# A change to a kernel

A Trainium2 kernel in Tile. Each change is traced through the code before it is run; then its result is given, and at the end why.

## The inputs

From the reference program:

~~~python
D_MODEL = 2048
BATCH = 1
SEQ = 512
DEPTH = 1
N_MIXERS = 4
N_SWA = (DEPTH + 3) // N_MIXERS
N_RWKV = (DEPTH + 2) // N_MIXERS
N_MLSTM = (DEPTH + 1) // N_MIXERS
N_FOX = DEPTH // N_MIXERS
SWA_HEAD_DIM = 64
SWA_HEADS = D_MODEL // SWA_HEAD_DIM
SWA_KV_HEADS = SWA_HEADS // 8
SWA_GROUP = SWA_HEADS // SWA_KV_HEADS
SWA_WIDTH = SWA_HEADS * SWA_HEAD_DIM
SWA_KV_WIDTH = SWA_KV_HEADS * SWA_HEAD_DIM
SWA_IN = 2 * SWA_WIDTH + 2 * SWA_KV_WIDTH
SWA_WINDOW = 128
SWA_BLOCK = 128
REL_BUCKETS = 32
REL_MAX_DIST = 128
RWKV_HEAD_DIM = 64
RWKV_HEADS = D_MODEL // RWKV_HEAD_DIM
RWKV_DECAY_LORA = 96
RWKV_AAA_LORA = 96
RWKV_N_MIX = 6
MLSTM_HEADS = 8
MLSTM_V_DIM = D_MODEL // MLSTM_HEADS
MLSTM_QK_DIM = MLSTM_V_DIM // 2
MLSTM_QK_WIDTH = MLSTM_HEADS * MLSTM_QK_DIM
MLSTM_V_WIDTH = MLSTM_HEADS * MLSTM_V_DIM
MLSTM_IN = 2 * MLSTM_QK_WIDTH + 3 * MLSTM_V_WIDTH + 2 * MLSTM_HEADS
MLSTM_CHUNK = 128
FOX_HEAD_DIM = 64
FOX_HEADS = D_MODEL // FOX_HEAD_DIM
FOX_BLOCK = 128
def setup_inputs(seed=0):
    out = dict(first_inputs(seed))
    for name, value in second_inputs(seed + 1).items():
        if name != "x":
            out[name + "_2"] = value
    return out
def setup_inputs(seed=0):
    import zlib
    import numpy as np
    out = dict(_drawn_inputs(seed))
    spreads = {}
    factors = {'swa_norm': 4.766,
     'swa_q_gain': 8.0,
     'swa_k_gain': 8.0,
     'swa_sinks': 8.0,
     'attn_norm_w_2': 4.489,
     'diff_subln_w_2': 7.967,
     'mla_q_norm_w_2': 8.0,
     'mla_kv_norm_w_2': 8.0,
     'final_norm_w_2': 2.865}
    for name, (base, spread) in spreads.items():
        noise = np.random.default_rng([zlib.crc32(name.encode()), seed]).standard_normal(out[name].shape)
        drawn = base * np.exp(spread * noise) if base else spread * noise
        out[name] = __import__('jax').numpy.asarray(drawn.astype(out[name].dtype))
    for name, factor in factors.items():
        out[name] = (out[name] * factor).astype(out[name].dtype)
    return out
~~~

## The kernel

This version passes the check below. Parts that the changes do not touch are left out, as marked.

~~~python
from contextlib import ExitStack
import math
import concourse.bass as bass
import concourse.tile as tile
from concourse import mybir
from concourse._compat import with_exitstack
from concourse.masks import make_identity
F32 = mybir.dt.float32
F32R = mybir.dt.float32r
ACTF = mybir.ActivationFunctionType
ALU = mybir.AluOpType
AX = mybir.AxisListType
PSUM = bass.MemoryType.PSUM
DRAM = bass.MemoryType.DRAM
D = 2048
KT = 16
S = 512
NTB = 4
# ... lines 19 to 23 left out
ZROW = 384
LAM0 = 0.8 - 0.6 * math.exp(0.0)
RATE_V, RATE_QK, RATE_G = 0.7, 0.55, 0.5
def f32(ap):
    return ap.bitcast(F32)
@with_exitstack
def mixer_kernel(ctx, tc, x, rel_bias, swa_norm, w_in1, q_gain, k_gain, sinks, w_out1,
                 meta, attn_norm, w_in2, dlam, subln, qnorm, w_uq, kvnorm, w_ukv, w_out2,
                 fnorm, c_hot, c_out, c_rel, c_mask, c_cos, c_sin, out):
    nc = tc.nc
    class Pools:
        def __init__(self):
            self.open = {}
        def __call__(self, name, bufs=1, side=None, space=None):
            kw = dict(name=name, bufs=bufs)
            if side:
                kw["side"] = side
            if space is not None:
                kw["space"] = space
            else:
                kw["reuse_waits"] = "tile"
            cm = tc.tile_pool(**kw)
            p = cm.__enter__()
            self.open[name] = cm
            return p
# ... lines 49 to 55 stand in the diff
    wp = P("w", side="left")
    ps_pj = P("ps_pj", bufs=4, space=PSUM)
    ps_sc = P("ps_sc", bufs=2, space=PSUM)
    ps_tp = P("ps_tp", bufs=2, space=PSUM)
    def pj():
        return ps_pj.tile([128, 512], F32, tag="pj", name="pj")
    def tpt():
        return ps_tp.tile([128, 4, 128], F32, tag="tp", name="tp")
    x = x[0]
    w_in1 = w_in1[0]
    w_out1 = w_out1[0]
    w_in2 = w_in2[0]
    w_uq = w_uq[0]
    w_ukv = w_ukv[0]
    w_out2 = w_out2[0]
    out = out[0]
    ot1_d = dram.tile([KT, 128, S], F32, name="ot1_d")
    ot2_d = dram.tile([KT, 128, S], F32, name="ot2_d")
    x1_d = dram.tile([S, D], F32, name="x1_d")
    bm_d = dram.tile([32, 128 * 385], F32, name="bm_d")
    rs_d = dram.tile([32, 128], F32, name="rs_d")
    def split(h, l, src, scale=None):
        kw = {} if scale is None else {"scale": scale}
        nc.scalar.activation(out=h, in_=src, func=ACTF.Copy, **kw)
        if scale is None:
# ... lines 81 to 91 left out
    class Weights:
# ... lines 93 to 103 left out
        def chunk(self, src, nk, kper, width, ndma=2):
            per = kper * ndma
            base = len(self.units)
            for r in range(0, nk, per):
                n = min(per, nk - r)
                self.raws.append((src, r, n, width))
                for i in range(r, r + n, kper):
                    m = min(kper, nk - i)
                    self.units.append((len(self.raws) - 1, (i - r) * width, m * width))
            return base, kper, width
        def load(self, r):
            src, k0, n, width = self.raws[r]
            raw = wp.tile([128, 1024], F32, tag="raw", name="raw", bufs=RAWB)
            if len(src.shape) == 2:
                nc.sync.dma_start(
                    out=raw[:, :n * width].rearrange("p (k c) -> p k c", c=width),
                    in_=src[k0 * 128:(k0 + n) * 128, :].rearrange("(k p) c -> p k c", p=128))
            else:
                g = src.shape[1]
                for j in range(n):
                    nc.sync.dma_start(
                        out=raw[:, j * width:(j + 1) * width].rearrange("p (g c) -> p g c", g=g),
                        in_=src[(k0 + j) * 128:(k0 + j + 1) * 128])
            self.raw_t[r] = raw
        def high(self, u):
            while self.nu < len(self.units) and self.nu <= u:
                r, o, n = self.units[self.nu]
                while self.nr < len(self.raws) and self.nr <= r + RAWB - 2:
                    self.load(self.nr)
                    self.nr += 1
                h = self.pool.tile([128, 512], F32R, tag="wh", name="wh", bufs=self.wb)
                nc.scalar.activation(out=h[:, :n], in_=self.raw_t[r][:, o:o + n], func=ACTF.Copy)
                self.hl[self.nu] = [h, None]
                self.nu += 1
        def low(self, u):
            while self.nl < len(self.units) and self.nl <= u:
                self.high(self.nl)
                r, o, n = self.units[self.nl]
                h = self.hl[self.nl][0]
                l = self.pool.tile([128, 512], F32R, tag="wl", name="wl", bufs=self.wb)
                nc.vector.tensor_tensor(out=l[:, :n], in0=self.raw_t[r][:, o:o + n], in1=f32(h[:, :n]),
                                        op=ALU.subtract)
                self.hl[self.nl][1] = l
                self.nl += 1
        def get(self, ch, k, kmin=None):
# ... lines 149 to 151 left out
            self.low(u)
            if self.nl < self.nu:
                self.low(min(self.nl, lim))
            else:
                self.high(min(self.nu, lim))
# ... lines 157 to 160 left out
    W = Weights()
    class Flow:
# ... lines 163 to 170 left out
        def defer(self, n, fn):
            self.later.append([n, fn])
        def post(self, fn):
            self.posts.append(fn)
        def run_posts(self):
            while self.posts:
                self.posts.pop(0)()
        def feed(self, pieces):
            self.extra.extend(pieces)
        def run_due(self):
            for d in self.later:
                if d[0] <= 0:
                    self.later.remove(d)
                    self.run_posts()
                    d[1]()
                    return
        def unit(self):
            self.run_posts()
# ... lines 189 to 192 left out
            while self.credit >= 1.0 and self.extra:
# ... lines 194 to 197 left out
        def plan(self, need, units):
            n = 0
            for nd, fn in self.extra:
                if nd == need:
                    break
                n += 1
            self.rate = n / units
        def pump(self):
            need, fn = self.extra.pop(0)
            assert need is None or need in self.done, need
            self.run_posts()
            fn()
        def require(self, tag):
            while tag not in self.done:
                self.pump()
                self.pumped += 1
        def flush_later(self):
            while self.later:
                d = min(self.later, key=lambda d: d[0])
                self.later.remove(d)
                self.run_posts()
                d[1]()
            self.run_posts()
        def flush(self):
            self.flush_later()
            while self.extra:
                self.pump()
            self.flush_later()
    F = Flow()
    def split(h, l, src, scale=None, src_l=None):
        kw = {} if scale is None else {"scale": scale}
        nc.scalar.activation(out=h, in_=src, func=ACTF.Copy, **kw)
        def low():
            if scale is None:
                nc.vector.tensor_tensor(out=l, in0=src, in1=f32(h), op=ALU.subtract)
            else:
                nc.vector.scalar_tensor_tensor(
                    out=l, in0=src, scalar=scale, in1=f32(h), op0=ALU.mult, op1=ALU.subtract)
        F.post(low)
    def k_order(nk, nb):
# ... lines 238 to 242 left out
        return [(k, b, min(k_ for k_, _ in o[i:])) for i, (k, b) in enumerate(o)]
    def proj_n(ch, nk, lhs, outs, evac):
        for k, b, km in k_order(nk, len(outs)):
            wh, wl = W.get(ch, k, km)
# ... lines 247 to 253 left out
    def proj_t(ch, nk, items, keep=False):
        for k, b, km in k_order(nk, len(items)):
            cols, parts, evac = items[b]
            wh, wl = W.get(ch, k, 0 if keep else km)
# ... lines 258 to 269 left out
    c_kv = W.chunk(w_in1[:, 2048:2560], KT, 1, 512)
    c_q = [W.chunk(w_in1[:, g * 512:(g + 1) * 512], KT, 1, 512) for g in range(4)]
    c_g1 = [W.chunk(w_in1[:, 2560 + c * 512:2560 + (c + 1) * 512], KT, 1, 512) for c in range(4)]
    c_o1 = [W.chunk(w_out1[:, c * 512:(c + 1) * 512], KT, 1, 512) for c in range(4)]
    c_cq = W.chunk(w_in2[:, 4096:4608], KT, 1, 512)
    c_ck = W.chunk(w_in2[:, 4608:4928], KT, 1, 320)
    c_pe = W.chunk(uq3[:, :, 128:192], 4, 1, 512)
    c_m, c_dqk, c_dv = {}, {}, {}
    def reg_m(h):
        q = W.chunk(uq3[:, h, 0:128], 4, 4, 128)
        if h % 2 == 0:
            kv = W.chunk(w_ukv[:, h * 256:(h + 2) * 256], 2, 1, 512)
        else:
            kv = W.chunk(w_ukv[:, h * 256:h * 256 + 128], 2, 2, 128)
        c_m[h] = (q, kv)
    def reg_dqk(h):
        c_dqk[h] = W.chunk(a3[:, 0:2, h * 128:(h + 1) * 128], KT, 2, 256)
    def reg_dv(h):
        c_dv[h] = W.chunk(a3[:, 2, h * 128:(h + 1) * 128], KT, 4, 128)
# ... lines 289 to 295 left out
    c_g2 = [W.chunk(w_in2[:, o:o + 512], KT, 1, 512) for o in (4928, 5440, 3072, 3584)]
    wo2 = [w_out2[1024:2048], w_out2[0:1024]]
    c_o2 = [[W.chunk(w_[:, c * 512:(c + 1) * 512], 8, 1, 512) for w_ in wo2] for c in range(4)]
    identr = const.tile([128, 128], F32R, name="identr")
    ident = f32(identr)
    mhalf = const.tile([128, 8], F32, name="mhalf")
    ones2 = const.tile([128, 2], F32, name="ones2")
    gcols = const.tile([128, 39], F32, name="gcols")
    nsink = const.tile([128, 32], F32, name="nsink")
    gkq = const.tile([128, 64], F32, name="gkq")
    rb2 = const.tile([128, LK], F32, name="rb2")
    rstd1 = const.tile([128, NTB], F32, name="rstd1")
    rstd2 = const.tile([128, NTB], F32, name="rstd2")
    mrstd = const.tile([128, 1], F32, name="mrstd")
    nlam = const.tile([128, 1], F32, name="nlam")
    G1, G2, GQ, GKV, GSUB = 0, 16, 32, 36, 38
    xa = P("xa", side="left")
    xh1 = xa.tile([128, KT, S], F32R, tag="h", name="xh1")
    xl1 = xa.tile([128, KT, S], F32R, tag="l", name="xl1")
    bvec = rb2[:32, :384]
    xs = P("xs", side="right")
    def load_x(c, parts=1):
        t = xs.tile([128, NTB, 512], F32, tag="x", name="xcol", bufs=3)
        n = 512 // parts
        for i in range(parts):
            o = c * 512 + i * n
            nc.sync.dma_start(out=t[:, :, i * n:(i + 1) * n],
                              in_=x[:, o:o + n].rearrange("(t p) c -> p t c", p=128))
        return t
    grow = xs.tile([39, 128], F32, name="grow")
    def load_g(r, ap):
        n = ap.shape[1] // 128
# ... lines 328 to 337 stand in the diff
    nc.scalar.activation(out=warm, in_=warm, func=ACTF.Exp)
    eye = xs.tile([128, 128], F32, name="eye")
    make_identity(nc, eye)
# ... lines 341 to 346 stand in the diff
    ss1 = xs.tile([128, NTB, 4], F32, name="ss1")
    def squares(xcol, c, ss, pool, t):
        junk = pool.tile([128, 512], F32, tag="junk", name="junk", bufs=1)
        nc.scalar.activation(out=junk, in_=xcol[:, t, :], func=ACTF.Square,
                             accum_out=ss[:, t, c:c + 1])
    def x_to_t(xcol, c, i, xh, xl, off, gbase, alt=False):
        k = 4 * c + i
        tp = ps_sc.tile([128, 4, 128], F32, tag="sc", name="xtp") if alt else tpt()
        for t in range(NTB):
            nc.tensor.transpose(tp[:, t, :], xcol[:, t, i * 128:(i + 1) * 128], ident)
        split(xh[:, k, off:off + S], xl[:, k, off:off + S],
              tp.rearrange("p t c -> p (t c)"), gcols[:, gbase + k:gbase + k + 1])
    def row_bcast(dst, col, n=128):
        o = ps_sc.tile([128, 512], F32, tag="sc", name="rbps")
        nc.tensor.matmul(o[:, :n], lhsT=col[:n].to_broadcast([n, 128]), rhs=ident[:n, :n],
                         start=True, stop=True)
        nc.scalar.activation(out=dst, in_=o[:, :n], func=ACTF.Copy)
    kv_ps = [pj() for _ in range(NTB)]
    bd = bm_d[0:1, 0:1]
    def misc_a():
        for r, ap in ((16, attn_norm), (32, qnorm), (36, kvnorm), (38, subln)):
            load_g(r, ap)
        srow = xs.tile([128, 32], F32, name="srow")
        nc.sync.dma_start(out=srow, in_=sinks[0].partition_broadcast(128))
        gq_t = xs.tile([128, 64], F32, name="gq_t")
        gk_t = xs.tile([128, 64], F32, name="gk_t")
        nc.sync.dma_start(out=gq_t, in_=q_gain[0].partition_broadcast(128))
        nc.sync.dma_start(out=gk_t, in_=k_gain[0].partition_broadcast(128))
        relt = xs.tile([32, 32], F32, name="relt")
        hot = xs.tile([32, 384], F32, name="hot")
        outm = xs.tile([32, 384], F32, name="outm")
        nc.sync.dma_start(out=relt, in_=rel_bias)
        nc.sync.dma_start(out=hot, in_=c_hot)
        nc.sync.dma_start(out=outm, in_=c_out)
        lrow = xs.tile([128, 256], F32, name="lrow")
        nc.sync.dma_start(out=lrow, in_=dlam[0].rearrange("a b -> (a b)").partition_broadcast(128))
        return srow, gq_t, gk_t, relt, hot, outm, lrow
    def spread(g):
        nc.sync.dma_start(
            out=bass.AP(tensor=bd.tensor, offset=bd.offset + g * 8 * 128 * 385,
                        ap=[[128 * 385, 8], [385, 128], [1, 383]]),
            in_=bvec[8 * g:8 * g + 8, 0:383].unsqueeze(1).to_broadcast([8, 128, 383]))
    def misc_c():
        gps = tpt()
        nc.tensor.transpose(gps[:, 0, :39], grow, ident[:39, :39])
        nc.vector.tensor_copy(out=gcols[:, 16:39], in_=gps[:, 0, 16:39])
    def misc_b(srow, gq_t, gk_t, relt, hot, outm, lrow):
        nc.vector.tensor_scalar(out=nsink, in0=srow, scalar1=-1.0, scalar2=None, op0=ALU.mult)
        nc.vector.scalar_tensor_tensor(out=gkq, in0=gq_t, scalar=-0.125, in1=gk_t,
                                       op0=ALU.mult, op1=ALU.mult)
        bps = ps_sc.tile([128, 512], F32, tag="sc", name="bps")
        nc.tensor.matmul(bps[:32, :384], lhsT=relt, rhs=hot, start=True, stop=True)
        nc.vector.scalar_tensor_tensor(out=bvec, in0=bps[:32, :384], scalar=-1.0, in1=outm,
                                       op0=ALU.mult, op1=ALU.add)
        spread(0)
        ljunk = xs.tile([128, 64], F32, name="ljunk")
        ldot = xs.tile([128, 2], F32, name="ldot")
        for i in range(2):
            nc.vector.tensor_tensor(out=ljunk, in0=lrow[:, i * 128:i * 128 + 64],
                                    in1=lrow[:, i * 128 + 64:i * 128 + 128], op=ALU.mult)
            nc.vector.tensor_reduce(out=ldot[:, i:i + 1], in_=ljunk, axis=AX.X, op=ALU.add)
        nc.scalar.activation(out=ldot, in_=ldot, func=ACTF.Exp)
        nc.vector.tensor_tensor(out=nlam, in0=ldot[:, 1:2], in1=ldot[:, 0:1], op=ALU.subtract)
        nc.vector.tensor_scalar(out=nlam, in0=nlam, scalar1=-LAM0, scalar2=None, op0=ALU.add)
    sq_done = set()
# ... lines 412 to 419 stand in the diff
            mi = misc_a()
        if k == 10:
# ... lines 422 to 433 stand in the diff
                    squares(xc[q // 4], q // 4, ss1, xs, q % 4)
        if k == 13:
            ssr = xs.tile([128, NTB], F32, name="ssr")
            nc.vector.tensor_reduce(out=ssr, in_=ss1, axis=AX.X, op=ALU.add)
            rsqrt_mean(rstd1, ssr, D)
        F.run_posts()
        for b in range(NTB):
            ah = xh1[:, k, b * 128:(b + 1) * 128]
            al = xl1[:, k, b * 128:(b + 1) * 128]
# ... lines 443 to 451 stand in the diff
    vt = [p1.tile([128, 4, 2, 64], F32R, name=f"v{t}") for t in range(NTB)]
    def hstat():
        return p1.tile([128, 8], F32, tag="st", name="st", bufs=4)
    def qn_t():
        return p1.tile([128, 512], F32, tag="qn", name="qn", bufs=4)
    def qs_t():
        return p1.tile([128, 8, 2, 64], F32R, tag="qs", name="qs", bufs=4)
    kn_all = p1.tile([128, 4, 256], F32, tag="p", name="kn_all", bufs=2)
    for t in range(NTB):
        ps = kv_ps[t]
        nc.scalar.activation(out=kn_all[:, t, :], in_=ps[:, 0:256], func=ACTF.Copy, scale=rstd1[:, t:t + 1])
        split(vt[t][:, :, 0, :], vt[t][:, :, 1, :], ps[:, 256:512].rearrange("p (g d) -> p g d", g=4),
              rstd1[:, t:t + 1])
    def k_norm(t):
        kn = kn_all[:, t, :]
        kn3 = kn.rearrange("p (g d) -> p g d", g=4)
        sq = qn_t()
        nc.scalar.activation(out=sq[:, :256], in_=kn, func=ACTF.Square)
        st = hstat()
        nc.vector.tensor_reduce(out=st[:, :4], in_=sq[:, :256].rearrange("p (g d) -> p g d", g=4),
                                axis=AX.X, op=ALU.add)
        rsqrt_mean(st[:, :4], st[:, :4], 64)
        nc.vector.tensor_tensor(out=kn3, in0=kn3, in1=gkq.unsqueeze(1).to_broadcast([128, 4, 64]),
                                op=ALU.mult)
        nc.vector.tensor_tensor(out=kn3, in0=kn3,
# ... lines 477 to 509 left out
    def swa_q(g):
        ps = [pj() for _ in range(NTB)]
# ... lines 512 to 544 left out
        proj_n(c_q[g], KT, lambda k, b: (xh1[:, k, b * 128:(b + 1) * 128],
                                         xl1[:, k, b * 128:(b + 1) * 128]), ps, evac)
    def swa_pieces():
# ... lines 548 to 596 left out
        def s2(n, kb):
# ... lines 598 to 602 left out
            for b in range(4):
                nc.tensor.transpose(tp[:, b, :], st[n]["p"][:, b, kb * 128:(kb + 1) * 128], ident)
# ... lines 605 to 632 left out
        for n in range(N + 2):
# ... lines 634 to 641 left out
            out_p.append((need, first))
            if n >= 2:
                out_p.append((None, lambda n=n: s3(n - 2)))
            if cur:
                out_p.append((None, lambda n=n: s1(n, 1)))
            if prev:
                out_p.append((None, lambda n=n: s2(n - 1, 0)))
            if prev and items[n - 1][1] > 0:
                out_p.append((None, lambda n=n: s2(n - 1, 1)))
# ... lines 651 to 653 left out
    F.rate = 0.6
# ... lines 655 to 657 left out
        swa_q(g)
    def gate_evac(ps, rb, o, c, h, l, pool, wait):
        gs = pool.tile([128, 512], F32, tag="gs", name="gs", bufs=4)
        th = pool.tile([128, 512], F32, tag="th", name="th", bufs=4)
        nc.vector.tensor_tensor(out=gs, in0=ps, in1=rb, op=ALU.mult)
        nc.scalar.activation(out=th, in_=gs, func=ACTF.Tanh, scale=0.5)
        def rest():
            nc.vector.scalar_tensor_tensor(out=gs, in0=th, scalar=1.0, in1=gs, op0=ALU.add, op1=ALU.mult)
            nc.vector.scalar_tensor_tensor(out=gs, in0=o, scalar=c, in1=gs, op0=ALU.mult, op1=ALU.mult)
            split(h, l, gs)
        F.defer(wait, rest)
    og = {}
    def gate1(c):
        ps = [pj() for _ in range(4)]
        def load():
            og["o"] = og["gp"].tile([128, 4, S], F32, tag="oin", name="oin", bufs=2)
            nc.sync.dma_start(out=og["o"], in_=ot1_d[4 * c:4 * c + 4].rearrange("k p c -> p k c"))
        def evac(m):
            if c == 0 and m == 0:
                F.flush()
                P.close("p1")
                og["p"] = P("og1", side="right")
                og["h"] = og["p"].tile([128, KT, S], F32R, name="ogh1")
                og["l"] = og["p"].tile([128, KT, S], F32R, name="ogl1")
                og["gp"] = P("gp1", side="right")
                load()
            k = 4 * c + m
            gate_evac(ps[m], rb2[:, :S], og["o"][:, m, :], 0.5, og["h"][:, k, :], og["l"][:, k, :], og["gp"],
                      7 if c == 0 else 4)
        if c:
            F.defer(20, load)
        proj_t(c_g1[c], KT, [(slice(m * 128, (m + 1) * 128),
                              [(ps[m], lambda k: (xh1[:, k, :], xl1[:, k, :]))],
                              lambda m=m: evac(m)) for m in range(4)])
# ... lines 692 to 697 stand in the diff
    xb = P("xb", side="left")
    xh2 = xb.tile([128, KT, LK], F32R, tag="h", name="xh2")
    xl2 = xb.tile([128, KT, LK], F32R, tag="l", name="xl2")
    XR = {}
    def open_xr():
        F.flush_later()
        P.close("gp1")
        XR["p"] = P("xr", side="right")
        XR["ss"] = XR["p"].tile([128, NTB, 4], F32, name="ss2")
        XR[0] = load_r(0)
        meta_in()
    def load_r(c):
        xr = XR["p"].tile([128, NTB, 512], F32, tag="xr", name="xr", bufs=2)
        nc.sync.dma_start(out=xr, in_=x[:, c * 512:(c + 1) * 512].rearrange("(t p) c -> p t c", p=128))
        return xr
    def meta_in():
        xr_p = XR["p"]
        mt = xr_p.tile([16, D], F32, name="mt")
        nc.sync.dma_start(out=mt, in_=meta)
        mss = xr_p.tile([16, 1], F32, name="mss")
        mjunk = xr_p.tile([16, D], F32, name="mjunk")
        def rest():
            nc.scalar.activation(out=mjunk, in_=mt, func=ACTF.Square, accum_out=mss)
            rsqrt_mean(mrstd[:16], mss, D, rows=16)
            mps = ps_tp.tile([128, KT, 16], F32, tag="tp", name="mps")
            for k in range(KT):
                nc.tensor.transpose(mps[:, k, :], mt[:, k * 128:(k + 1) * 128], ident[:16, :16])
            mg = xr_p.tile([128, KT, 16], F32, name="mg")
            nc.vector.tensor_tensor(
                out=mg, in0=mps, in1=gcols[:, G2:G2 + 16].unsqueeze(2).to_broadcast([128, KT, 16]),
# ... lines 728 to 731 left out
    def out1(c):
        if c:
            XR[c] = load_r(c)
        ps = [pj() for _ in range(NTB)]
        def evac(t):
# ... lines 737 to 739 left out
            if t == NTB - 1:
                for i in range(4):
                    F.defer(4 + 2 * i, lambda i=i: x_to_t(xr, c, i, xh2, xl2, META, G2))
# ... lines 743 to 752 left out
        proj_n(c_o1[c], KT, lambda k, b: (og["h"][:, k, b * 128:(b + 1) * 128],
# ... lines 754 to 760 left out
    def tok(k, b):
        c = slice(META + b * 128, META + (b + 1) * 128)
# ... lines 763 to 768 left out
    def open_b2():
        P.close("xr", "og1")
        ms = P("ms", side="left")
        B2["cqh"] = ms.tile([128, 4, S], F32R, name="cqh")
        B2["cql"] = ms.tile([128, 4, S], F32R, name="cql")
        CW = 2 * LK + 128
        B2["ckh"] = ms.tile([128, CW], F32R, name="ckh")
        B2["ckl"] = ms.tile([128, CW], F32R, name="ckl")
        B2["kph"] = ms.tile([128, LK], F32R, name="kph")
        B2["kpl"] = ms.tile([128, LK], F32R, name="kpl")
        B2["qpt"] = ms.tile([128, 8, S], F32R, name="qpt")
        p2c = P("p2c", side="right")
        lat = P("lat", side="right")
        for nm_, shape, src in (
                ("relm", [128, LK], c_rel), ("mask", [128, LK], c_mask),
                ("cosq", [128, NTB, 32], c_cos[META:, :].rearrange("(t p) c -> p t c", p=128)),
                ("sinq", [128, NTB, 32], c_sin[META:, :].rearrange("(t p) c -> p t c", p=128)),
                ("cosm", [16, 32], c_cos[:META, :]), ("sinm", [16, 32], c_sin[:META, :])):
            t = (p2c if shape[1] == LK else lat).tile(shape, F32, name=nm_)
            nc.sync.dma_start(out=t, in_=src)
            B2[nm_] = t
        B2["rsub"] = p2c.tile([128, 32], F32, name="rsub")
        B2["p2c"] = p2c
        B2["lat"] = lat
    def small(name, n=4, bufs=4):
# ... lines 794 to 799 stand in the diff
            F.flush_later()
            open_b2()
            B2["css"] = small("css", bufs=1)
            B2["cqn"] = B2["lat"].tile([128, NTB, 512], F32, name="cqn")
        css, cqn = B2["css"], B2["cqn"]
        rs = rstd2[:, t:t + 1]
        c1 = css[:, t:t + 1]
        nc.scalar.activation(out=cqn[:, t, :], in_=cq_ps[t], func=ACTF.Copy, scale=rs)
        j = wide()
        nc.scalar.activation(out=j[:, :512], in_=cqn[:, t, :], func=ACTF.Square, accum_out=c1)
        rsqrt_mean(c1, c1, 512)
        nc.vector.tensor_scalar(out=cqn[:, t, :], in0=cqn[:, t, :], scalar1=c1, scalar2=None, op0=ALU.mult)
        if t == NTB - 1:
            for k in range(4):
                def tr(k=k):
                    tp = tpt()
                    for t_ in range(NTB):
                        nc.tensor.transpose(tp[:, t_, :], cqn[:, t_, k * 128:(k + 1) * 128], ident)
                    split(B2["cqh"][:, k, :], B2["cql"][:, k, :], tp.rearrange("p a b -> p (a b)"),
                          gcols[:, GQ + k:GQ + k + 1])
                F.defer(10 + 2 * k, tr)
    proj_n(c_cq, KT, tok, cq_ps, cq_evac)
    ck_ps = [pj() for _ in range(NTB)]
    ck_m = ps_tp.tile([128, 512], F32, tag="tp", name="ck_m")
    def ck_evac(b):
# ... lines 825 to 859 left out
    def ck_tr(k):
# ... lines 861 to 863 left out
        for t in range(NTB):
            nc.tensor.transpose(tp[:, t, :], ckn[:, t, k * 128:(k + 1) * 128], ident)
        c = slice(k * LK + META, (k + 1) * LK)
        split(B2["ckh"][:, c], B2["ckl"][:, c], tp.rearrange("p a b -> p (a b)"), g)
        tp = ps_sc.tile([128, 512], F32, tag="sc", name="cktp")
        nc.tensor.transpose(tp[:, :16], ckn[:16, 4, k * 128:(k + 1) * 128], ident[:16, :16])
        c = slice(k * LK, k * LK + META)
# ... lines 871 to 887 left out
    proj_n(c_ck, KT, tok_m, [p_[:, :320] for p_ in ck_ps + [ck_m]], ck_evac)
    pe_ps = [pj() for _ in range(NTB)]
# ... lines 890 to 930 left out
    def halves(src):
        return [lambda k: src(k, slice(0, HALF)), lambda k: src(k, slice(HALF, LK))]
    def xk(k, c):
        return xh2[:, k, c], xl2[:, k, c]
    def ckx(k, c):
        c = slice(k * LK + c.start, k * LK + c.stop)
        return B2["ckh"][:, c], B2["ckl"][:, c]
    heads = {}
    def mla_proj(h):
# ... lines 940 to 947 left out
        pq = pj()
        proj_t(cq_, 4, [(slice(0, 128), [(pq, lambda k: (B2["cqh"][:, k, :], B2["cql"][:, k, :]))],
                         lambda: split(qh, ql, pq))])
        pk = [pj(), pj()]
        hv = halves(ckx)
        def kev():
            for i in range(2):
                c = slice(i * HALF, (i + 1) * HALF)
                split(kh[:, c], kl[:, c], pk[i][:, :HALF], -1.0)
        proj_t(ckv, 2, [(slice(0, 128), [(pk[i][:, :HALF], hv[i]) for i in range(2)], kev)], keep=h % 2 == 0)
        if h % 2 == 0:
# ... lines 959 to 963 left out
            for b0 in (0, 2, 4):
                pv = pj()
                nb = min(2, 5 - b0)
                for b in range(b0, b0 + nb):
                    o = pv[:, (b - b0) * 256:(b - b0 + 1) * 256].rearrange("p (a c) -> p a c", a=2)
                    for k in range(2):
                        wh, wl = W.get(ckv, k, 0)
                        wh = wh.rearrange("p (a c) -> p a c", a=2)[:, :, 128:]
                        wl = wl.rearrange("p (a c) -> p a c", a=2)[:, :, 128:]
                        if b < 4:
                            ah, al = ckx(k, slice(b * 128, (b + 1) * 128))
                        else:
                            c = slice(2 * LK + 64 * k, 2 * LK + 64 * k + 64)
# ... lines 977 to 988 left out
    def diff_qk(h):
        half = [slice(0, 64), slice(64, 128)]
        pq = pj()
        pk = [pj(), pj()]
# ... lines 993 to 1008 left out
        def kev():
            ks = heads["d", h][2]
            t = wide()
            for i in range(2):
                c = slice(i * HALF, (i + 1) * HALF)
# ... lines 1014 to 1016 left out
        proj_t(c_dqk[h], KT, [
            (slice(0, 128), [(pq, lambda k: xk(k, slice(META, LK)))], qev),
            (slice(128, 256), [(pk[i][:, :HALF], hv[i]) for i in range(2)], kev)])
    def diff_v(h):
        p2 = B2["p2"]
        pk = [pj(), pj()]
        hv = halves(xk)
        def ev():
            t = wide()
            for i in range(2):
                c = slice(i * HALF, (i + 1) * HALF)
# ... lines 1028 to 1033 left out
            def tr():
                tp = tpt()
                for b in range(4):
                    nc.tensor.transpose(tp[:, b, :], t[:, b * 128:(b + 1) * 128], ident)
                split(vh[:, 0:4].rearrange("p a b -> p (a b)"), vl[:, 0:4].rearrange("p a b -> p (a b)"),
                      tp.rearrange("p a b -> p (a b)"))
            def tr2():
                tp = tpt()
                nc.tensor.transpose(tp[:64, 0, :], te, ident)
# ... lines 1043 to 1049 left out
        proj_t(c_dv[h], KT, [(slice(0, 128), [(pk[i][:, :HALF], hv[i]) for i in range(2)], ev)])
# ... lines 1051 to 1054 left out
    def attn_pieces():
# ... lines 1056 to 1058 left out
        def s1(n, comp):
# ... lines 1060 to 1067 left out
            qs = slice(j * 128, (j + 1) * 128)
# ... lines 1069 to 1072 left out
            for pi, (a, b) in enumerate(parts):
                sc = ps_sc.tile([128, 512], F32, tag="sc", name="sc2")
                o = sc[:, :b - a]
                if diff:
                    r = slice(64 * comp, 64 * comp + 64)
# ... lines 1078 to 1093 left out
            st[n]["p"].append(p)
# ... lines 1095 to 1108 left out
        def s2(n):
# ... lines 1110 to 1119 left out
            if j == 0:
                z = slice(col(3, 256), col(3, 384))
# ... lines 1122 to 1125 left out
            for kb in range(j + 1):
                nc.tensor.transpose(tp[:, kb, :], p[:, kb * 128:(kb + 1) * 128], ident)
# ... lines 1128 to 1133 left out
        def s2b(n):
# ... lines 1135 to 1144 left out
            nc.tensor.transpose(tp[:64, 0, :], pe, ident)
            split(hd["pbh"], hd["pbl"], tp[:64, 0, :].rearrange("p (j c) -> p j c", j=4)[:, :, 16:32])
        def s3(kind, h, part):
# ... lines 1148 to 1153 left out
            for kb in ((0, 1), (2, 3))[part]:
                q0 = min(kb, 2) * 128
                c = slice(col(kb, q0), col(kb, S))
# ... lines 1157 to 1183 left out
            F.post(fin)
        out_p = []
        N = len(items)
        for n in range(N + 3):
            cur = items[n] if n < N else None
            prev = items[n - 1] if 1 <= n <= N else None
            old = items[n - 2] if 2 <= n <= N + 1 else None
            older = items[n - 3] if n >= 3 else None
            def first(n=n, cur=cur, prev=prev):
                if cur:
                    s1(n, 0)
                if prev:
                    norm(n - 1)
            out_p.append(((cur[0], cur[1]) if cur else None, first))
            hend = old and old[2] == 3
            if hend:
                out_p.append((None, lambda o=old: s3(o[0], o[1], 0)))
            if cur and cur[0] == "d":
                out_p.append((None, lambda n=n: s1(n, 1)))
            if hend:
                out_p.append((None, lambda o=old: s3(o[0], o[1], 1)))
            if prev:
                out_p.append((None, lambda n=n: s2(n - 1)))
                if prev[2] == 3:
                    out_p.append((None, lambda n=n: s2b(n - 1)))
# ... lines 1209 to 1214 stand in the diff
    diff_qk(0)
    mla_proj(0)
    for h in range(8):
        F.plan(("d", h), 15)
        diff_v(h)
        if h < 7:
            F.plan(("m", h + 1), 34 + 4 + 2 + 3 * (h % 2))
            mla_proj(h + 1)
            diff_qk(h + 1)
    G = {}
    def sub_rows():
        tp = tpt()
        nc.tensor.transpose(tp[:32, 0, :], B2["rsub"], ident)
        rsr = const.tile([32, 128], F32, name="rsr")
        nc.vector.tensor_copy(out=rsr, in_=tp[:32, 0, :])
        nc.sync.dma_start(out=rs_d, in_=rsr)
    def gate2(c):
        ps = [pj() for _ in range(4)]
        def load():
            gp = G["gp"]
            r0 = (4 * c + 8) % 16
            G["o"] = gp.tile([128, 4, S], F32, tag="oin", name="oin2", bufs=2)
            nc.sync.dma_start(out=G["o"], in_=ot2_d[r0:r0 + 4].rearrange("k p c -> p k c"))
            if c >= 2:
                G["r"] = gp.tile([128, 4, S], F32, tag="rsb", name="rsb", bufs=1)
                for m in range(4):
                    src = rs_d[4 * (r0 + m):4 * (r0 + m) + 4, :].rearrange("a b -> (a b)")
                    nc.sync.dma_start(out=G["r"][:, m, :], in_=src.partition_broadcast(128))
                o, r = G["o"], G["r"]
                for m in range(4):
                    F.defer(16 + 3 * m, lambda m=m: nc.vector.tensor_tensor(
                        out=o[:, m, :], in0=o[:, m, :], in1=r[:, m, :], op=ALU.mult))
        def evac(m):
            if c == 0 and m == 0:
                F.flush()
                sub_rows()
                P.close("ms", "p2", "p2c")
                ogp = P("og2", side="right")
                G["h"] = ogp.tile([128, KT, S], F32R, name="ogh2")
                G["l"] = ogp.tile([128, KT, S], F32R, name="ogl2")
                G["sw"] = ogp.tile([128, 1], F32, name="sw")
                nc.vector.tensor_scalar(out=G["sw"], in0=gcols[:, GSUB:GSUB + 1],
                                        scalar1=(1.0 - LAM0) * 0.5, scalar2=None, op0=ALU.mult)
                G["gp"] = P("gp2", side="right")
                load()
            k = 4 * c + m
            row = (k + 8) % 16
            gate_evac(ps[m], rb2[:, META:], G["o"][:, m, :], G["sw"] if row < 8 else 0.5,
                      G["h"][:, k, :], G["l"][:, k, :], G["gp"], 7 if c == 0 else 4)
        if c:
            F.defer(20, load)
        proj_t(c_g2[c], KT, [(slice(m * 128, (m + 1) * 128),
# ... lines 1267 to 1272 stand in the diff
    fin = P("fin", side="left")
    hf = fin.tile([128, NTB, D], F32, name="hf")
    fb = fin.tile([128, D], F32, name="fb")
    ss3 = fin.tile([128, NTB, 5], F32, name="ss3")
    sr3 = fin.tile([128, NTB], F32, name="sr3")
    nc.sync.dma_start(out=fb, in_=fnorm.partition_broadcast(128))
    def open_ring():
        F.flush_later()
        P.close("gp2")
        W.pool, W.wb = P("wr", side="right"), KT
    def out2(c):
        cs = slice(c * 512, (c + 1) * 512)
        def evac(t, o, a, b):
            d = hf[:, t, a:b]
            nc.vector.tensor_tensor(out=d, in0=o, in1=d, op=ALU.add)
            junk = fin.tile([128, 512], F32, tag="junk", name="junk", bufs=2)
            i = c if b - a == 512 else 3 + (a - 1536) // 256
            nc.scalar.activation(out=junk[:, :b - a], in_=d, func=ACTF.Square, accum_out=ss3[:, t, i:i + 1])
            if b == D:
                last(t, 4 if b - a == 512 else 5)
            nc.vector.tensor_tensor(out=d, in0=d, in1=fb[:, a:b], op=ALU.mult)
        def last(t, n):
            s1 = sr3[:, t:t + 1]
            nc.vector.tensor_reduce(out=s1, in_=ss3[:, t, :n], axis=AX.X, op=ALU.add)
            rsqrt_mean(s1, s1, D)
            F.defer(2, lambda: scale(t, s1))
        def scale(t, s1):
            for q in range(4):
                d = hf[:, t, q * 512:(q + 1) * 512]
                if q % 2:
                    nc.scalar.activation(out=d, in_=d, func=ACTF.Copy, scale=s1)
                    nc.sync.dma_start(out=out[t * 128:(t + 1) * 128, (q - 1) * 512:(q + 1) * 512],
                                      in_=hf[:, t, (q - 1) * 512:(q + 1) * 512])
                else:
                    nc.vector.tensor_scalar(out=d, in0=d, scalar1=s1, scalar2=None, op0=ALU.mult)
        def part(o, k, t, km, a, b):
            wh, wl = W.get(c_o2[c][k // 8], k % 8, km - k // 8 * 8)
            wh, wl = wh[:, a:b], wl[:, a:b]
            r = slice(t * 128, (t + 1) * 128)
            ah, al = G["h"][:, k, r], G["l"][:, k, r]
            mm(o, ah, wh, k == 0, False)
            mm(o, ah, wl, False, False)
            mm(o, al, wh, False, k == KT - 1)
            if k == KT - 1:
                evac(t, o, c * 512 + a, c * 512 + b)
            F.unit()
        if c < 3:
            ps = [pj() for _ in range(NTB)]
            for k, t, km in k_order(KT, NTB):
                part(ps[t], k, t, km, 0, 512)
            return
        for t, a, b in [(0, 0, 512), (1, 0, 512), (2, 0, 512), (3, 0, 256), (3, 256, 512)]:
            o = pj()
            for k in range(KT):
                part(o[:, :b - a], k, t, 0, a, b)
    for c in range(4):
        cs = slice(c * 512, (c + 1) * 512)
        nc.sync.dma_start(out=hf[:, :, cs], in_=x1_d[:, cs].rearrange("(t p) c -> p t c", p=128))
    F.defer(14, open_ring)
# ... lines 1332 to 1337 stand in the diff
    f = np.float32
    dist = np.arange(128)
    df = np.maximum(dist, 1).astype(f)
    large = 16 + (np.log(df / f(16)) / f(math.log(8.0)) * f(16)).astype(np.int32)
    bucket = np.where(dist < 16, dist, np.minimum(large, 31))
    hot = np.zeros((32, 384), f)
    outm = np.full((32, 384), BIG, f)
    for d in range(128):
        hot[bucket[d], 255 - d] = 1.0
        outm[:, 255 - d] = 0.0
    rel = np.arange(128)[:, None] + 400 - np.arange(LK)[None, :]
    relm = np.where(rel >= 0, rel, BIG).astype(f)
    mask = np.where(rel >= 0, 0.0, BIG).astype(f)
    inv = (np.float64(10000.0) ** (-np.arange(32) / 32.0)).astype(f)
    ang = (np.arange(LK, dtype=f)[:, None] * inv[None, :]).astype(np.float64)
    return [("hot", hot), ("outm", outm), ("rel", relm), ("mask", mask),
            ("cos", np.cos(ang).astype(f)), ("sin", np.sin(ang).astype(f))]
_INS = ["x", "rel_bias", "swa_norm", "swa_w_in", "swa_q_gain", "swa_k_gain", "swa_sinks", "swa_w_out",
        "meta_tokens_2", "attn_norm_w_2", "w_in_2", "diff_lambda_2", "diff_subln_w_2",
        "mla_q_norm_w_2", "w_uq_2", "mla_kv_norm_w_2", "w_ukv_2", "w_out_2", "final_norm_w_2"]
def kernel(**inputs):
    import numpy as _np
    import concourse.bacc as _bacc
    import concourse.tile as _tile
    from concourse import mybir as _mybir
# ... lines 1363 to 1366 left out
    for name, a in pairs:
        arrays[f"in_{name}_dram"] = a
        args.append(nc.dram_tensor(f"in_{name}_dram", a.shape, _mybir.dt.from_np(a.dtype), kind="ExternalInput").ap())
    args.append(nc.dram_tensor("out_0_dram", (1, 512, 2048), _mybir.dt.float32, kind="ExternalOutput").ap())
# ... lines 1371 to 1374 left out
~~~

## The check

Each version is built for the chip and then run in the instruction-level simulator with its race detector on. The run must end, and the outputs must be finite and agree with the reference within bounds. A version can fail by a data race, a semaphore race, a deadlock, NaN or inf, wrong values, a read of memory that it has not written, or a refusal by the build. The simulator fills memory that was never written with NaN and refuses most reads of bytes that still belong to an earlier tile. Tile gives a tile its slot at its first write; tiles of one tag take their slots in the order in which the code first writes them, while other ready work may be reordered; a deadlock over slots is found when the kernel is built.

## Change 1, to the kernel above

~~~diff
--- before.py
+++ after.py
@@ -49,7 +49,16 @@
         def close(self, *names):
             for n in names:
                 self.open.pop(n).__exit__(None, None, None)
-    ctx.enter_context(tc.manual_schedule(engines={mybir.EngineType.Activation}))
+    in_order = []
+    def phase(engines):
+        while in_order:
+            in_order.pop().__exit__(None, None, None)
+        if engines:
+            in_order.append(tc.manual_schedule(engines=engines))
+            in_order[0].__enter__()
+    ACT, DVE, PE = mybir.EngineType.Activation, mybir.EngineType.DVE, mybir.EngineType.PE
+    POOL, SP = mybir.EngineType.Pool, mybir.EngineType.SP
+    phase({ACT,PE,DVE})
     P = Pools()
     dram = P("dram", space=DRAM)
     const = P("const", side="left")
@@ -328,10 +337,10 @@
         nc.sync.dma_start(out=grow[r:r + n, :], in_=ap[0].rearrange("(k p) -> k p", p=128))
     load_g(0, swa_norm)
     xc = [xs.tile([128, NTB, 512], F32, tag="x", name="xcol", bufs=3)]
-    for i in range(2):
-        nc.sync.dma_start(out=xc[0][:, :, i * 256:(i + 1) * 256],
-                          in_=x[:, i * 256:(i + 1) * 256].rearrange("(t p) c -> p t c", p=128))
-        W.load(i)
+    for i, (a, b) in enumerate(((0, 128), (128, 256), (256, 512))):
+        nc.sync.dma_start(out=xc[0][:, :, a:b], in_=x[:, a:b].rearrange("(t p) c -> p t c", p=128))
+        if i % 2 == 0:
+            W.load(i // 2)
     W.nr = 2
     warm = xs.tile([128, 1], F32, name="warm")
     nc.gpsimd.memset(warm, 0.0)
@@ -341,6 +350,11 @@
     nc.vector.memset(mhalf, -0.5)
     nc.vector.memset(ones2, 1.0)
     nc.vector.tensor_copy(out=identr, in_=eye)
+    warm_ps = pj().rearrange("p (a b) -> p a b", b=128)
+    def warm_up(n):
+        for i in range(n):
+            nc.tensor.transpose(warm_ps[:, i % 4, :], ident, ident)
+    warm_up(8)
     gps = tpt()
     nc.tensor.transpose(gps[:, 0, :16], grow[:16], ident[:16, :16])
     nc.vector.tensor_copy(out=gcols[:, 0:16], in_=gps[:, 0, :16])
@@ -412,8 +426,10 @@
     for c in range(1, 3):
         xc.append(load_x(c))
     x_to_t(xc[0], 0, 0, xh1, xl1, 0, G1)
+    W.high(0)
+    F.run_posts()
+    W.low(0)
     x_to_t(xc[0], 0, 1, xh1, xl1, 0, G1, True)
-    F.run_posts()
     for k in range(KT):
         if k == 2:
             xc.append(load_x(3))
@@ -422,12 +438,13 @@
             misc_b(*mi)
         if k == 11:
             misc_c()
+        F.run_posts()
         W.get(c_kv, k)
         wh, wl = W.get(c_kv, k)
         nx = k + 2
-        if nx < KT:
+        if 2 < nx < KT:
             x_to_t(xc[nx // 4], nx // 4, nx % 4, xh1, xl1, 0, G1, nx % 2 == 1)
-        if k < 12:
+        if 0 < k < 12:
             for q in ((k * 4) // 3, (k * 4) // 3 + 1):
                 if q < 16 and q not in sq_done:
                     sq_done.add(q)
@@ -443,9 +460,12 @@
             mm(kv_ps[b], ah, wh, k == 0, False)
             mm(kv_ps[b], ah, wl, False, False)
             mm(kv_ps[b], al, wh, False, k == KT - 1)
+            if k == 0 and b == 1:
+                x_to_t(xc[0], 0, 2, xh1, xl1, 0, G1)
             if b % 2:
                 W.get(c_kv, k)
     P.close("xs")
+    phase({ACT})
     p1 = P("p1", side="right")
     kth = p1.tile([128, 4, S], F32R, name="kth")
     ktl = p1.tile([128, 4, S], F32R, name="ktl")
@@ -692,6 +712,7 @@
     for t in range(NTB):
         F.defer(12 + t, lambda t=t: row_bcast(rb2[:, t * 128:(t + 1) * 128], rstd1[:, t:t + 1]))
     F.rate = 1.1
+    phase({ACT})
     for c in range(4):
         gate1(c)
     P.close("xa")
@@ -794,6 +815,7 @@
         return B2["p2c"].tile([128, n], F32, tag="sm_" + name, name=name, bufs=bufs)
     def wide():
         return B2["p2c"].tile([128, LK], F32, tag="wide", name="wide", bufs=2)
+    phase({})
     cq_ps = [pj() for _ in range(NTB)]
     def cq_evac(t):
         if t == 0:
@@ -1209,6 +1231,7 @@
             if older and older[2] == 3 and older[0] == "d":
                 out_p.append((None, lambda o=older: s4(o[1])))
         return out_p
+    phase({ACT})
     F.feed(attn_pieces())
     F.rate = 0.0
     F.defer(28, open_p2)
@@ -1267,6 +1290,7 @@
                               [(ps[m], lambda k: xk(k, slice(META, LK)))],
                               lambda m=m: evac(m)) for m in range(4)])
     F.plan(None if False else ('end',), 60)
+    phase({ACT})
     for c in range(4):
         gate2(c)
     P.close("xb")
@@ -1332,6 +1356,7 @@
     for c in range(4):
         out2(c)
     F.flush_later()
+    phase(None)
     P.close("fin", "wr", "og2", "ps_tp", "ps_sc", "ps_pj", "w", "const", "dram")
 def _constants():
     import numpy as np
~~~

### Trace

1. The diff hunk by hunk.
- Hunk 1 replaces the kernel-wide in-order Activation schedule with `phase(...)`, first `{ACT,PE,DVE}`.
- Hunk 2 loads x column block 0 in three pieces instead of two, with `W.load(0)` and `W.load(1)` between them.
- Hunk 3 adds `warm_ps` (tag "pj", one of 4 slots) and eight transposes into it.
- Hunk 4 adds `W.high(0)` and `W.low(0)`, and moves a `F.run_posts()`.
- Hunk 5 adds `F.run_posts()` at each trip, and changes two guards to `2 < nx < KT` and `0 < k < 12`.
- Hunk 6 adds `x_to_t` for tile 2 inside trip k=0 and enters `phase({ACT})` after "xs" closes.
- The rest enter `{ACT}`, `{}` or `None` at later places.

2. Phase helper. `in_order` holds at most one context; `phase` pops and exits it, then enters a new one if `engines` is true. `phase({})` passes an empty dict, which is false, so nothing is entered, and the next `phase({ACT})` finds an empty list. `phase(None)` exits the last context. Pools opened in one phase are closed in another; how the builder treats that is not printed. The new names `ACT`, `DVE`, `PE`, `POOL`, `SP` collide with no name in the printed lines.

3. Loads of x. The pieces 0:128, 128:256 and 256:512 cover 0:512 exactly. With i=0 `W.load(0)` runs, with i=2 `W.load(1)`; then `W.nr = 2`. Both raws are loaded once, as `W.nr` says. Every column of `xc[0]` is written.

4. Warm-up. `warm_ps` is [128, 512] fp32, one 2 KiB bank, viewed as 4 blocks of 128. `ident` is written by `nc.vector.tensor_copy(out=identr, in_=eye)` just above. The eight transposes write blocks 0,1,2,3,0,1,2,3 and nothing reads them. Does the fifth "pj" tile starve? `kv_ps` takes four more tiles, so `kv_ps[3]` reuses the first slot, whose only accessors are those transposes, earlier on the same PE stream. The Trainium skill's PSUM page says PSUM writes land in issue order, and the k=0 matmul starts its group afresh with `k == 0`. No wait is left open.

5. Before the loop. `x_to_t` for tile 0 writes a "tp" tile, ACT writes `xh1[0]`, and the low half is posted. `W.high(0)` reads raw 0, which is loaded. `F.run_posts()` issues low 0, and `W.low(0)` writes the weight low part from `hl[0]`. Then tile 1 goes into an "sc" tile and its low is posted.

6. Is `xl1` complete before each matmul? At k=0 the new `F.run_posts()` issues low 1. `nx` is 2, so `2 < nx` is false and tile 2 is skipped there. In the b loop at b=1, `x_to_t(xc[0], 0, 2, ...)` supplies it, and its low runs at the top of k=1. At k=1 `nx` is 3 and tile 3 is made; its low runs at the `F.run_posts()` before the b loop. At k=13 `nx` is 15, the last. Tiles 0 to 15 are each made once, before their matmuls at trips 0 to 15.

7. In-order PE, DVE and ACT: can slots cross? The "tp" and "sc" tags have two slots each. Tile 2's "tp" write comes after low 0 in program order, tile 3's "sc" write after low 1; lows are issued at least once per trip. No printed first write in this loop precedes the release it needs with a blocked DVE instruction between, so no cycle shows. The body of `W.get` that sets `lim`, and the value of `RAWB`, are left out.

8. Squares, with the second guard. The loop is `for q in ((k * 4) // 3, (k * 4) // 3 + 1)` with `q < 16 and q not in sq_done`. By hand over all trips now allowed:
- k=1: q = 1, 2
- k=2: q = 2, 3
- k=3: q = 4, 5
- k=4: 5, 6; k=5: 6, 7; k=6: 8, 9
- k=7: 9, 10; k=8: 10, 11; k=9: 12, 13
- k=10: 13, 14; k=11: 14, 15.

The old trip k=0 gave q = 0, 1. Value 1 is picked up by k=1, but q=0 arises only from k=0, since (k*4)//3 is at least 1 for k ≥ 1. So `0 < k < 12` drops `squares(xc[0], 0, ss1, xs, 0)`.

9. Is q=0 made elsewhere? `sq_done = set()` starts empty and stands directly before the hunk's first line. The old lines 412 to 451 are accounted for between the diff and the printed body, and none calls `squares` besides line 434. The added lines contain no `squares` call. `ss1 = xs.tile([128, NTB, 4], F32, name="ss1")` is followed at once by `def squares`; no memset of `ss1` is printed. Thus `ss1[:, 0, 0]` has no writer.

10. Who reads it? At k=13, `nc.vector.tensor_reduce(out=ssr, in_=ss1, axis=AX.X, op=ALU.add)` reads all [128, 4, 4], the unwritten column included. "xs" is the first right-side pool, so those bytes belong to no printed earlier tile; the simulator has NaN there. If the read were let through, `ssr[:, 0]` would become NaN, then `rstd1[:, 0]`, and `kn_all[:, 0, :]` and `vt[0]` through `scale=rstd1[:, t:t + 1]`. The read happens on every schedule.

11. Remaining phases. The later `phase({ACT})` calls change only which engines stay in order from there on; they move no access and no index. They come after the read in step 10 in any case.

12. Weighing. The certain fault is the reduce of `ss1` with column (t=0, c=0) never written, caused by skipping trip k=0 of the squares loop. It is a read of unwritten memory first, and NaN would be its consequence if the read were let through. Questions about phase contexts or slot cycles rest on unseen behaviour and rank below it. The forecast is a failure as an uninitialised read, with NaN the nearest alternative name for it.

Verdict before the run: it reads memory that it has not written, or goes out of bounds (chance of passing: 4 in 100).

### Result

The version read memory that it had not written, or went out of bounds.

~~~text
RuntimeError: Attempt to read data for sbuf tensor ss1_131 (id: 25) accessed memory that's partially uninitialized
~~~

## Trying a fix

Steps 8 to 10 found this fault. The message's `ss1_131` (id 25) is `ss1`, and "partially uninitialized" fits its one missing column, `q` = 0. The repair is to issue `q` = 0 in trip 1, keeping trip 0 free of squares; `sq_done` stops repeats.

~~~diff
--- before.py
+++ after.py
@@ -446,5 +446,5 @@
             x_to_t(xc[nx // 4], nx // 4, nx % 4, xh1, xl1, 0, G1, nx % 2 == 1)
         if 0 < k < 12:
-            for q in ((k * 4) // 3, (k * 4) // 3 + 1):
+            for q in range((k * 4) // 3 + 2):
                 if q < 16 and q not in sq_done:
                     sq_done.add(q)
~~~

Trip 1 now issues `q` = 0, 1, 2; later trips add the same values as before, up to 15 at trip 11, so all 16 columns are written before the reduce at `k == 13`. The extra Activation instruction reads `xc[0]` no later than `q` = 3 at trip 2 does, and takes no new slot in `xs` beyond the shared `junk`. The remaining risk is a fault in the later phases that the stopped run hid. Chance of passing: 88 in 100.

The patched version passed the check.

The pass confirms that `q` = 0 was what the reduce lacked and that no later phase hid a second fault from this check; the patched version was not run on a chip. It cures the fault: all 16 columns are written before `k == 13`. Nothing of the change is given up, trip 0 stays free of squares, and trip 1 issues three. No run tested the other hunks alone.

## Why change 1 failed

The check's own rule decides: a version can fail by a read of memory that it has not written, and the reduce's read of `ss1` was refused as such. Before the change, running the loop at trip 0 protected these lines, because that trip alone supplies the first column.

A chip would be harmed (not run): whatever those bytes held enters the sum of squares and hence `rstd1[:, 0:1]`, which scales the first 128 tokens.

The trace in hindsight. Steps 8 to 10 decided it, and they hold on recount. Step 7 rested partly on left-out lines (`W.get`, `RAWB`) and step 2 on unseen builder behaviour of `phase`. The failing run reached the simulator, so no slot deadlock was found at build time, and the patched version ran to the end with the same phases and slots. Both doubts are settled for this check. Step 1 is wrong on a point that decides nothing: `W.load(1)` runs at `i` = 2, after the third piece of x, not between the pieces.

To carry over. When a loop guard drops a trip, list which work items came only from that trip, and check that every byte a later instruction reads of their results is still written by another trip or elsewhere.
